# A change to a kernel

A Trainium2 kernel in raw Bass. Each change is traced through the code before it is run; then its result is given, and at the end why.

## The inputs

From the reference program:

~~~python
D_MODEL = 1024
BATCH = 1
SEQ = 512
DEPTH = 1
CHUNK = 64
Q_BLOCK = 128
HEAD_DIM = 64
FOX_HEADS = D_MODEL // 2 // HEAD_DIM
RWKV_HEADS = D_MODEL // 2 // HEAD_DIM
FOX_WIDTH = FOX_HEADS * HEAD_DIM
RWKV_WIDTH = RWKV_HEADS * HEAD_DIM
MIX_WIDTH = FOX_WIDTH + RWKV_WIDTH
DECAY_LORA = 64
AAA_LORA = 64
GATE_LORA = 160
D_FF = ((8 * D_MODEL // 3 + 255) // 256) * 256
NORM_EPS = 1e-6
LNX_EPS = 64e-5
FOX_COLS = 3 * FOX_WIDTH + FOX_HEADS
RWKV_COLS = 3 * RWKV_WIDTH + DECAY_LORA + AAA_LORA + GATE_LORA
W_IN_COLS = FOX_COLS + RWKV_COLS
HG_HEADS = 8
HG_DK = 128
HG_DV = 128
HG_CHUNK = 64
RET_HEADS = 4
RET_DK = 256
RET_DV = 512
RET_CHUNK = 128
ROPE_BASE = 10000.0
PEER_HEADS = 8
PEER_NKEYS = 128
PEER_N_EXPERTS = PEER_NKEYS * PEER_NKEYS
PEER_QDIM = 256
PEER_HALF = PEER_QDIM // 2
PEER_TOPK = 16
PEER_BLOCK = 128
IN_WIDTH = (2 * HG_HEADS * HG_DK + 2 * HG_HEADS * HG_DV + 2 * RET_HEADS * RET_DK
            + 2 * RET_HEADS * RET_DV + 2 * D_MODEL)
def setup_inputs(seed=0):
    out = dict(first_inputs(seed))
    for name, value in second_inputs(seed + 1).items():
        if name != "x":
            out[name + "_2"] = value
    return out
def setup_inputs(seed=0):
    import zlib
    import numpy as np
    out = dict(_drawn_inputs(seed))
    spreads = {}
    factors = {'rwkv_w_up': 8.0,
     'rwkv_ln_w': 2.92,
     'rwkv_ln_b': 2.941,
     'ffn_norm_post': 3.296,
     'norm_mix_w_2': 3.634,
     'hg_norm_w_2': 22.739,
     'norm_ffn_w_2': 29.352,
     'final_norm_w_2': 7.695}
    for name, (base, spread) in spreads.items():
        noise = np.random.default_rng([zlib.crc32(name.encode()), seed]).standard_normal(out[name].shape)
        drawn = base * np.exp(spread * noise) if base else spread * noise
        out[name] = __import__('jax').numpy.asarray(drawn.astype(out[name].dtype))
    for name, factor in factors.items():
        out[name] = (out[name] * factor).astype(out[name].dtype)
    return out
~~~

## The kernel

This version passes the check below. Parts that the changes do not touch are left out, as marked.

~~~python
from contextlib import ExitStack
import numpy as np
import concourse.bass as bass
from concourse import mybir
ALU = mybir.AluOpType
ACT = mybir.ActivationFunctionType
AX = mybir.AxisListType
F32 = mybir.dt.float32
F32R = mybir.dt.float32r
U32 = mybir.dt.uint32
P = 128
T = 512
D = 1024
KD = D // P
TT = T // P
C = 64
NCH = T // C
HD = 64
NPAIR = 4
FF = 2816
KF = FF // P
HG_H, HG_D = 8, 128
RET_H, RET_DK, RET_DV = 4, 256, 512
PEER_H, PEER_K, NKEY = 8, 16, 128
TG = 32
NTG = T // TG
JG = 8
NJG = NKEY // JG
RING = 4
NBANK = 4
MID = C // 2 - 1
NEG = -1.0e30
E_HALF = float(np.exp(-0.5))
N_FOX = 13
N_RW = 14
B_FOX = 0
B_RW = B_FOX + N_FOX
B_WOUT = B_RW + N_RW
B_FFN = B_WOUT + KD
B_DOWN = B_FFN + 2 * KF
B_HG = B_DOWN + 3 * KD
B_RET = B_HG + 4 * HG_H
B_MERGE = B_RET + 12 * RET_H
B_WOUT2 = B_MERGE + 5 * KD
B_PQ = B_WOUT2 + KD
B_U = B_PQ + 2 * PEER_H
B_V = B_U + NKEY
N_BLOCKS = B_V + NKEY
NU_ROUTE = 12
NU_GATES = 4
NU_REST = NKEY - NU_ROUTE * TT - NU_GATES * NTG
N_LOADED = -(-N_BLOCKS // RING) * RING
B_S = B_U + NU_ROUTE * TT
LEAD = 2
NHOT = 4
PARAMS = [("attn_pre", 8), ("attn_post", 8), ("mu", 15), ("w0", 4), ("a0", 4), ("k_k", 4), ("k_a", 4),
# ... lines 57 to 59 left out
PCOL, NPAR = {}, 0
# ... lines 61 to 63 left out
CONSTS = [("ident", 128), ("ones", 128), ("bones", 128), ("bmean", 128), ("strict_T", 128),
          ("strict", 128), ("incl_T", 128), ("neg", 128), ("iota", 128), ("reset", 512)]
CCOL, NCST = {}, 0
# ... lines 67 to 70 left out
    def __init__(self, eng, sem):
        self.eng, self.sem, self.n, self.loop = eng, sem, 0, 0
    def go(self, ins):
        self.n += 1
        ins.then_inc(self.sem, 1)
    def sync(self):
        self.eng.wait_ge(self.sem, self.n + self.loop)
    def __call__(self, ins):
        self.go(ins)
        self.sync()
    def enter(self, it, per, count):
        self.loop, self.at, self.per, self.count = it * per, self.n, per, count
    def leave(self):
        assert self.n - self.at == self.per, (self.n - self.at, self.per)
        self.n = self.at + self.per * self.count
        self.loop = 0
def build(nc, xt, par_d, cst_d, sel_d, rot_d, rmask_d, small_d, keys_d, wstream, gates_d, hidden_d, out):
    with ExitStack() as ctx:
        def sb(name, shape, dt=F32):
            return ctx.enter_context(nc.sbuf_tensor(name, shape, dt))
        def sem(name):
            return ctx.enter_context(nc.semaphore(name))
        NT = 75
        arena = sb("arena", [P, NT, T])
        base = nc.sbuf_base - NT * T * 4
        def over(name, first, tiles, dt=F32R):
            return nc.alloc_sbuf_tensor_at(name, [P, tiles, T], dt, offset=base + first * T * 4)
# ... lines 98 to 109 left out
        ring = sb("ring", [P, RING, D])
        ring_lo = nc.alloc_sbuf_tensor_at("ring_lo", [P, RING, D], F32R, offset=nc.sbuf_base - RING * D * 4)
        ring_hi = sb("ring_hi", [P, RING, D], F32R)
        par = sb("par", [P, NPAR])
        cst = sb("cst", [P, NCST])
        bank = [ctx.enter_context(nc.psum_tensor(f"bank{b}", [P, 512], F32)) for b in range(8)]
# ... lines 116 to 119 left out
        def tile(i):
            return arena[:, i, :]
        def cc(name):
            a, w = CCOL[name]
            return cst[:, a:a + w]
        def pp(name, i=0):
            return par[:, PCOL[name] + i:PCOL[name] + i + 1]
        def mask4(name):
            return cc(name).unsqueeze(1).to_broadcast([P, 4, 128])
        def small(a, n, dt=None):
            ap = arena[:, 64:68, :].rearrange("p a b -> p (a b)")[:, a:a + n]
            return ap if dt is None else ap.bitcast(dt)
# ... lines 132 to 142 left out
        def v4(ap):
            return ap.rearrange("p (g t) -> p g t", g=4)
        def ch(ap):
            return ap.rearrange("p (c t) -> p c t", t=C)
        loaded = [sem(f"loaded{r}") for r in range(RING)]
        block_used = sem("block_used")
        evac = sem("evac")
        in_x = [sem(f"in_x{i}") for i in range(4)]
        in_par, in_cst, in_small = sem("in_par"), sem("in_cst"), sem("in_small")
# ... lines 152 to 156 left out
        fc_z, fc_ln = sem("forget_z"), sem("forget_ln")
        cum_ready, exp_ready, hg_exp = sem("decays_cumulated"), sem("decays_exp"), sem("hg_chunk_decays")
        lb_ready = sem("lower_bound")
        tk_sub, tk_exp = sem("route_shifted"), sem("route_exp")
        w_split = sem("weights_split")
        split_hi = sem("split_hi")
        u_hi, u_lo = sem("expert_hi"), sem("expert_split")
        scaled = sem("scaled")
        hi_ready = sem("hi_ready")
        xs_ready = sem("xs_ready")
# ... lines 167 to 169 left out
        shifted = sem("shifted")
# ... lines 171 to 187 left out
        def xr(k):
            return xres[:, k, :]
        XS = [(xs[:, k, :], xs[:, KD + k, :]) for k in range(KD)]
        XG = [(xg[:, k, :], xg[:, KD + k, :]) for k in range(KD)]
        GW = [[(gw[:, 16 * (1 - b) + j, :], gw[:, 16 * (1 - b) + JG + j, :]) for j in range(JG)] for b in range(2)]
        HID = [(hid[:, k, :], hid[:, KF + k, :]) for k in range(KF)]
        OHL = [(o_hi[k // 8][:, k % 8, :], o_lo[k // 8][:, k % 8, :]) for k in range(24)]
        TA, TR, TB, TK = 0, 4, 8, 12
        Q0, K0, VF0, VT0 = 16, 20, 24, 28
        RR, RK, RV, LAT, GL, GFT, RAW = 32, 36, 40, 44, 45, 46, 47
        DTMP = 49
        RA, LW, RG, KKT, BON, OF = 50, 54, 58, 24, 66, 62
        DT4, RT4 = (48, 49, 24, 25), 66
        EL = 16
        MA, MB, MK, MV = 16, 20, 24, 28
        WT, U0, UU, SH = 32, 36, 54, 50
        HS = [[40, 41, 42, 43, 44, 45, 46, 47], [48, 49, 70, 71, 72, 73, 74, 50]]
        ORW = 66
        SMALL, SELT = 72, 70
        PT0, PR0 = 66, 68
        NORM = [(60, 62, 63), (66, 68, 69), (66, 68, 16), (16, 18, 19), (16, 18, 19), (16, 18, 19), (32, 34, 35)]
        SUMS = [4, 4, 4, 4, 4, 4, 0]
        MO = [None, 24, None, 66]
        YY = 36
        MS = [(40, 41), (42, 43), (44, 45), (46, 47), (48, 49), (70, 71), (72, 73), (16, 17)]
        GND, GNS, GNR = 40, 44, 70
        HGT = dict(F=16, LF=17, K=18, CU=19, CC=20, EP=21, EM=22, I=23, G=24, Q=25, KD=26, QD=27, IT=28, KT=29,
                   AM=30, SQ=31, RT=32, R2=33, X=34, S=lambda c: tile(35 + c // 4)[:, (c % 4) * P:(c % 4 + 1) * P])
        OHG, ORET = 51, 59
        RTT = dict(Q=16, K=18, VF=20, QR=24, KR=26, VT=28, AM=32, T=32, SQ=36, RT=37, R2=38, G=39, COS=43, MASK=45)
        MRG, MGT = 16, 24
        WO2 = 27
        PQ, PSUB = 32, 28
        PST, PBIG, PTT = 48, 20, 28
        UT = 72
        GBUF = 32
        HV, GV, OUT = 32, 48, 40
        RW_PE, RW_ACT, RW_DVE = 28, 16, 12
        block = ctx.enter_context(nc.Block())
        @block.sync
        def _(sp):
            sp.wait_ge(in_x[2], 16)
            for r in range(RING):
                sp.dma_start(ring[:, r, :], wstream[r]).then_inc(loaded[r], 16)
            with sp.Fori(1, N_BLOCKS // RING) as i:
                for r in range(RING):
                    sp.wait_ge(block_used, i * RING + (r + 1 - RING))
                    sp.dma_start(ring[:, r, :], wstream[bass.ds(i * RING + r, 1)].rearrange("a p n -> (a p) n")
                                 ).then_inc(loaded[r], 16)
            for n in range(N_BLOCKS // RING * RING, N_BLOCKS):
                sp.wait_ge(block_used, n + 1 - RING)
                sp.dma_start(ring[:, n % RING, :], wstream[n]).then_inc(loaded[n % RING], 16)
            sp.wait_ge(out_ready, KD)
            sp.dma_start(out.rearrange("(k p) t -> p k t", p=P), arena[:, OUT:OUT + KD, :]).then_inc(stored, 16)
            sp.wait_ge(stored, 16)
        @block.tensor
        def _(pe):
            st = Steps(pe, pe_s)
            def ready(n, it=0, per=0):
                if n < B_S:
                    pe.wait_ge(w_split, it * per + (n + 1))
                else:
                    pe.wait_ge(u_lo, it * per + (n - B_S + 1))
            def three(out_, n, k, x, start, stop):
                wh, wl = ring_hi[:, n % RING, k * P:(k + 1) * P], ring_lo[:, n % RING, k * P:(k + 1) * P]
                pe.matmul(out_, wh, x[0], start=start, stop=False, skip_group_check=True)
                pe.matmul(out_, wh, x[1], start=False, stop=False, skip_group_check=True)
                return pe.matmul(out_, wl, x[0], start=False, stop=stop, skip_group_check=True)
            def product(q, blocks, rhs, it=0, per_q=0, per_n=0, chunk_wait=None):
                if q >= NBANK:
                    pe.wait_ge(evac, it * per_q + q - NBANK + 1)
                k = 0
                total = sum(c for _, c in blocks)
                for n, c in blocks:
                    ready(n, it, per_n)
                    for j in range(c):
                        if chunk_wait is not None:
                            chunk_wait(k)
                        mm = three(bank[q % NBANK][:, :], n, j, rhs[k], k == 0, k == total - 1)
                        k += 1
                    mm.then_inc(block_used, 1)
            def norm_sum(i, k):
                pe.wait_ge(sq_ready, KD * i + k + 1)
                mm = pe.matmul(bank[SUMS[i]][:, :], cc("ones"), tile(NORM[i][0] + k % 2), start=(k == 0), stop=(k == KD - 1),
                               skip_group_check=True)
                mm.then_inc(sq_used if k < KD - 1 else sum_ready, 1)
            def norm_sums(i, parts):
                for k in range(parts):
                    norm_sum(i, k)
            pe.wait_ge(in_cst, 16)
            norm_sums(0, KD)
            def xs_chunks(u):
                return lambda k: pe.wait_ge(xs_ready, KD * u + k + 1)
            for n in range(N_FOX):
                product(n, [(n, KD)], XS, chunk_wait=xs_chunks(0) if n == 0 else None)
            q = N_FOX + N_RW
            def rw_quarter(i):
                n, part = N_FOX + i // 4, i % 4
                if part == 0:
                    pe.wait_ge(evac, n - 1)
                    ready(n)
                for k in (2 * part, 2 * part + 1):
                    mm = three(bank[n % 2][:, :], n, k, XS[k], k == 0, k == KD - 1)
                if part == 3:
                    mm.then_inc(block_used, 1)
            for s in range(TT):
                pe.wait_ge(evac, N_FOX)
                for m in range(NPAIR):
                    tr = pe.transpose(bank[4 + s][:, m * P:(m + 1) * P], tile(VF0 + m)[:, s * P:(s + 1) * P], cc("ident"))
# ... lines 297 to 348 left out
            def head_sums(b, m, src):
                for t in range(TT):
                    mm = pe.matmul(bank[b][:, t * 8 + 2 * m:t * 8 + 2 * m + 2], src[:, t * P:(t + 1) * P],
                                   cc("bones").rearrange("p (e d) -> p e d", e=2)[:, :, 0], start=True, stop=True,
                                   skip_group_check=True)
                return mm
            def spread(first, banks):
                for m in range(NPAIR):
                    for t in range(TT):
                        mm = pe.transpose(bank[banks[m]][:, t * P:(t + 1) * P], tile(first + t)[:, m * P:(m + 1) * P], cc("ident"))
                return mm
# ... lines 360 to 447 left out
            def head_scores(h, k):
                m, e = h // 2, h % 2
                rows = slice(e * HD, (e + 1) * HD)
                for g in range(TT):
                    cols = slice(g * P, (g + 1) * P)
                    mm = pe.matmul(bank[2 * e + k][:, cols], tile((TK, TB)[k] + m)[rows, cols], tile(TR + m)[rows, cols],
                                   start=True, stop=True, skip_group_check=True)
                mm.then_inc(rw_pe, 1)
# ... lines 456 to 546 left out
            H_ = HGT
# ... lines 548 to 552 left out
                    tr = pe.transpose(bank[4][:, g * P:(g + 1) * P], tile(H_["I"])[:, g * P:(g + 1) * P], cc("ident"))
# ... lines 554 to 556 left out
                    tr = pe.transpose(bank[5][:, g * P:(g + 1) * P], tile(H_["KD"])[:, g * P:(g + 1) * P], cc("ident"))
# ... lines 558 to 560 left out
                    mm = pe.matmul(bank[6][:, cols], tile(H_["KD"])[:, cols], tile(H_["QD"])[:, cols],
                                   start=True, stop=True, skip_group_check=True)
# ... lines 563 to 583 left out
            R_ = RTT
# ... lines 585 to 587 left out
                def v_by_token(s):
                    if s >= 2:
                        pe.wait_ge(rt_act, h * 9 + s - 1)
                    else:
                        pe.wait_ge(evac, h * 12 + q + 8)
                    for j in range(4):
                        tr = pe.transpose(bank[4 + 3 * (s % 2)][:, j * P:(j + 1) * P], tile(R_["VF"] + j)[:, s * P:(s + 1) * P],
                                          cc("ident"))
                    tr.then_inc(rt_pe, 1)
                def scores(s):
                    if s == 0:
                        pe.wait_ge(rt_dve, h * 12 + 1 + 4)
                    if s >= 2:
                        pe.wait_ge(rt_dve, h * 12 + 1 + 4 + s - 1)
                    b = bank[5 + s % 2]
                    n = T - s * P
                    for j in range(2):
                        mm = pe.matmul(b[:, 0:n], tile(R_["KR"] + j)[:, s * P:(s + 1) * P], tile(R_["QR"] + j)[:, s * P:T],
                                       start=(j == 0), stop=(j == 1))
                    mm.then_inc(rt_pe, 1)
# ... lines 608 to 716 left out
        def _(act):
            st = Steps(act, act_s)
            def A(out_, in_, f, **kw):
                return act.activation(out_, in_, f, **kw)
            act.dma_start(par[:, :], par_d).then_inc(in_par, 16)
            act.dma_start(cst[:, :], cst_d).then_inc(in_cst, 16)
            for i in range(4):
                act.dma_start(xres[:, 2 * i:2 * i + 2, :], xt.rearrange("(k p) t -> p k t", p=P)[:, 2 * i:2 * i + 2, :]
                              ).then_inc(in_x[i], 16)
            act.dma_start(arena[:, SMALL:SMALL + 3, :], small_d).then_inc(in_small, 16)
            act.dma_start(arena[32:40, SELT:SELT + 2, :].rearrange("p a b -> p (a b)"), sel_d).then_inc(in_small, 16)
            act.wait_ge(in_par, 16)
            def norm_square(i, k, src):
                if k >= 2:
                    act.wait_ge(sq_used, (KD - 1) * i + k - 1)
                elif i:
                    act.wait_ge(root_used, i)
                A(tile(NORM[i][0] + k % 2), src(k), ACT.Square).then_inc(sq_ready, 1)
            def norm_root(i):
                act.wait_ge(sum_ready, i + 1)
                A(tile(NORM[i][0]), bank[SUMS[i]][:, :], ACT.Sqrt, scale=1.0 / D, bias=pp("eps")).then_inc(root_ready, 1)
            def norm_squares(i, src, first_wait):
                for k in range(KD):
                    first_wait(k)
                    norm_square(i, k, src)
                norm_root(i)
            def xs_hi(src, wait):
                for k in range(KD):
                    wait(k)
                    A(XS[k][0], src(k), ACT.Copy).then_inc(hi_ready, 1)
            def norm_hi(i, count):
                xs_hi(lambda k: tile(NORM[i][2] + k % 2), lambda k: act.wait_ge(scaled, count + k + 1))
            norm_squares(0, xr, lambda k: act.wait_ge(in_x[k // 2], 16))
            norm_hi(0, 0)
            for n in range(N_FOX):
                act.wait_ge(block_used, n + 1)
                A(tile((Q0 + n, K0 + n - 4, RAW, VF0 + n - 9)[0 if n < 4 else 1 if n < 8 else 2 if n == 8 else 3]),
                  bank[n % NBANK][:, :], ACT.Copy).then_inc(evac, 1)
                if n == 10:
                    act.wait_ge(shifted, 1)
                    act.wait_ge(fc_z, 1)
                    z = arena[32:40, BON + 1, :]
                    st(A(z, z, ACT.Exp, scale=-1.0))
                    A(z, z, ACT.Ln, bias=1.0).then_inc(fc_ln, 1)
            q = N_FOX + N_RW
            for s in range(TT):
                act.wait_ge(vt_ready, s + 1)
                A(tile(VT0 + s), bank[4 + s][:, :], ACT.Copy).then_inc(vt_out, 1)
            units = [(h, t) for h in range(8) for t in range(TT)]
            def fox_exp(u):
                h, t = units[u]
                n = (t + 1) * P
                act.wait_ge(fmax, u + 1)
                if u >= 2:
                    act.wait_ge(ft_ready, u - 1)
                A(tile(PR0 + u % 2)[:, 0:n], bank[4 + u % 2][:, 0:n], ACT.Exp, scale=0.125, bias=stat[:, 32 + u:33 + u],
                  accum_out=stat[:, 64 + u % 32:65 + u % 32]).then_inc(fexp, 1)
            def fox_copy(u):
                h, t = units[u]
                n = (t + 1) * P
                act.wait_ge(ft_ready, u + 1)
                if u >= 2:
                    act.wait_ge(fo_ready, u - 1)
                A(tile(PT0 + u % 2)[:, 0:n], bank[6 + u % 2][:, 0:n], ACT.Copy).then_inc(ft_out, 1)
                if h % 2 == 1 and t == TT - 1:
                    act.wait_ge(fo_ready, u + 1)
                    m = h // 2
                    A(tile(OF + m), bank[2 + m % 2][:, :], ACT.Copy).then_inc(fo_out, 1)
            fox_exp(0)
            for u in range(len(units)):
                if u + 1 < len(units):
                    fox_exp(u + 1)
                fox_copy(u)
                if u % 2 == 1 and u < 2 * N_RW:
                    n = N_FOX + u // 2
                    act.wait_ge(block_used, n + 1)
                    if n >= 14:
                        act.wait_ge(shifted, n - 13)
                    A(tile(RAW + n % 2), bank[n % 2][:, :], ACT.Copy).then_inc(evac, 1)
            act.wait_ge(shifted, N_RW + 1)
            A(tile(LAT)[0:64, :], tile(LAT)[0:64, :], ACT.Tanh).then_inc(rw_act, 1)
            A(tile(GL), tile(GL), ACT.Sigmoid).then_inc(rw_act, 1)
            A(tile(GFT)[0:32, :], tile(GFT)[0:32, :], ACT.Sigmoid).then_inc(rw_act, 1)
            for m in range(NPAIR):
                act.wait_ge(rw_pe, 3 * m + 1)
                A(tile(LW + m), bank[0][:, :], ACT.Sigmoid, bias=pp("w0", m)).then_inc(rw_act, 1)
                act.wait_ge(rw_pe, 3 * m + 2)
                A(tile(RA + m), bank[1][:, :], ACT.Sigmoid, bias=pp("a0", m)).then_inc(rw_act, 1)
                act.wait_ge(rw_pe, 3 * m + 3)
                A(tile(RG + m), bank[2][:, :], ACT.Copy).then_inc(rw_act, 1)
# ... lines 807 to 855 left out
            act.wait_ge(rw_pe, bp + 8)
            A(roots[:, 0, :], bank[4][:, 0:TT * 8], ACT.Sqrt, scale=1.0 / HD, bias=pp("ln_eps")).then_inc(rw_act, 1)
            for k in range(4):
                act.wait_ge(rw_dve, bd + 4 + k + 1)
                A(XS[4 + k][0], tile(ORW + k), ACT.Copy).then_inc(hi_ready, 1)
            for k in range(KD):
                act.wait_ge(block_used, B_WOUT + 4 * (k // 4) + 2 + k % 4 // 2 + 1)
                A(tile(MO[1] + k), bank[q % NBANK][:, :], ACT.Copy).then_inc(evac, 1)
                q += 1
                act.wait_ge(evac, q)
                norm_square(1, k, lambda k: tile(MO[1] + k))
            norm_root(1)
            norm_squares(2, xr, lambda k: act.wait_ge(resid_ready, k + 1))
            norm_hi(2, KD)
            with act.Fori(0, KF // 2) as i:
                for j in range(4):
                    act.wait_ge(block_used, i * 4 + B_FFN + j + 1)
                    act.wait_ge(ffn_pair, i * 2 + j // 2 + 1)
                    A(gu[:, j, :], bank[(q + j) % NBANK][:, :], ACT.Silu if j % 2 == 0 else ACT.Copy).then_inc(evac, 1)
            q += 2 * KF
            act.wait_ge(ffn_pair, KF + 2)
            for k in range(KD):
                act.wait_ge(block_used, B_DOWN + 3 * (k + 1))
                A(tile(MO[3] + k), bank[q % NBANK][:, :], ACT.Copy).then_inc(evac, 1)
                q += 1
                act.wait_ge(evac, q)
                norm_square(3, k, lambda k: tile(MO[3] + k))
            norm_root(3)
            norm_squares(4, xr, lambda k: act.wait_ge(resid_ready, KD + k + 1))
            H_ = HGT
            act.dma_start(arena[:, RTT["COS"]:RTT["COS"] + 2, :], rot_d).then_inc(in_rot, 16)
            act.dma_start(arena[:, RTT["MASK"]:RTT["MASK"] + 4, :], rmask_d).then_inc(in_rot, 16)
            act.wait_ge(lb_ready, 1)
            A(lbt[:, 1:3, :], lbt[:, 1:3, :], ACT.Exp).then_inc(lb_ready, 1)
            norm_hi(4, 2 * KD)
            with act.Fori(0, HG_H) as h:
                act.wait_ge(block_used, h * 4 + B_HG + 1)
                A(tile(H_["F"]), bank[q % NBANK][:, :], ACT.Sigmoid).then_inc(evac, 1)
                act.wait_ge(hg_dve, h * 6 + 2)
                A(tile(H_["LF"]), tile(H_["F"]), ACT.Ln).then_inc(hg_act, 1)
                act.wait_ge(hg_dve, h * 6 + 3)
                A(dch[:, 4, 0:NCH], ch(tile(H_["CU"]))[:, :, MID], ACT.Exp).then_inc(hg_exp, 1)
                A(tile(H_["EP"]), tile(H_["CC"]), ACT.Exp).then_inc(hg_exp, 1)
                A(tile(H_["EM"]), tile(H_["CC"]), ACT.Exp, scale=-1.0).then_inc(hg_act, 1)
                for j, dst in ((1, "I"), (2, "Q")):
                    act.wait_ge(block_used, h * 4 + B_HG + j + 1)
                    A(tile(H_[dst]), bank[(q + j) % NBANK][:, :], ACT.Copy).then_inc(evac, 1)
                act.wait_ge(hg_pe, h * 6 + 1)
                A(tile(H_["IT"]), bank[4][:, :], ACT.Copy).then_inc(hg_act, 1)
# ... lines 905 to 914 left out
            R_ = RTT
# ... lines 916 to 940 left out
            def merged_hi(k):
                act.wait_ge(mg_dve, k + 1)
                A(XS[k][0], tile(MRG + k), ACT.Copy).then_inc(hi_ready, 1)
# ... lines 944 to 955 left out
            for k in range(KD):
                act.wait_ge(block_used, B_WOUT2 + k + 1)
                A(tile(WO2 + k), bank[q % NBANK][:, :], ACT.Copy).then_inc(evac, 1)
                q += 1
                act.wait_ge(resid_ready, 2 * KD + k + 1)
                A(XG[k][0], xr(k), ACT.Copy, scale=pp("ffn_norm", k)).then_inc(xg_hi, 1)
                norm_square(5, k, xr)
            norm_root(5)
            act.dma_start(arena[:, PSUB:PSUB + 4, :].rearrange("p a b -> p (a b)"), keys_d).then_inc(in_keys, 16)
            norm_hi(5, 3 * KD)
            q += 2 * PEER_H
            for t in range(TT):
                for b in range(4):
                    act.wait_ge(tk_pe, 4 * t + b + 1)
                    A(tile(PST + 4 * t + b), bank[4 + b][:, :], ACT.Copy).then_inc(tk_act, 1)
            def gelu(n, b, j, it=0, per=0):
                act.wait_ge(block_used, it * per + n + 1)
                act.wait_ge(hst[j % 2], it * (8 * per) + (16 * (j // 2) + 16))
                A(tile(UT + j % 2), bank[b % NBANK][:, :], ACT.Gelu_apprx_tanh).then_inc(evac, 1)
                act.wait_ge(evac, it * per + b + 1)
                act.dma_start(hidden_d[bass.ds(it * per + j, 1)].rearrange("a p n -> (a p) n"), tile(UT + j % 2)
                              ).then_inc(hst[j % 2], 16)
# ... lines 978 to 990 left out
            def expert_hi(n, it=0, per=0):
                r = n % RING
                act.wait_ge(loaded[r], it * (4 * per) + 16 * (n // RING + 1))
                A(ring_hi[:, r, :], ring[:, r, :], ACT.Copy).then_inc(u_hi, 1)
# ... lines 995 to 1017 left out
            def load(g, it=0):
                b = g % 2
                if g > 1:
                    act.wait_ge(ex_lo, it * 2 * JG + (g - 1) * JG)
                act.dma_start(arena[:, HV + 8 * b:HV + 8 * b + 8, :], hv[:, bass.ds(it * 2 * JG + g * JG, JG), :]
                              ).then_inc(gld[b], 16)
                act.dma_start(arena[:, GV + 8 * b:GV + 8 * b + 8, :].rearrange("p a b -> p (a b)").rearrange(
                    "p (g n) -> p g n", g=NTG), gv[:, 0:NTG, bass.ds(it * (2 * JG * TG) + g * (JG * TG), JG * TG)]
                              ).then_inc(gld[b], 16)
            def gated_hi(g, j, it=0):
                act.wait_ge(ex_prod, it * 2 * JG + g * JG + j + 1)
                A(GW[g % 2][j][0], tile(HV + 8 * (g % 2) + j), ACT.Copy).then_inc(ex_hi, 1)
# ... lines 1030 to 1048 left out
            def v_feed(g, it=0):
                for b in range(JG):
                    expert_hi(B_V + JG * g + b + LEAD, it, 2 * JG)
                    gated_hi(g + 1, b, it)
# ... lines 1053 to 1061 left out
            for b in range(JG - LEAD):
                expert_hi(N_BLOCKS - JG + LEAD + b)
            norm_squares(6, xr, lambda k: act.wait_ge(resid_ready, 3 * KD + k + 1))
        @block.gpsimd
        def _(pool):
            one = cst[:, CCOL["ones"][0]:CCOL["ones"][0] + 1].to_broadcast([P, D])
            def split(r, n, it, hi_done, lo_done):
                pool.wait_ge(loaded[r], it * 16 + 16)
                pool.tensor_tensor(ring_hi[:, r, :], ring[:, r, :], one, ALU.mult).then_inc(hi_done, 1)
                pool.wait_ge(hi_done, n + 1)
                pool.tensor_tensor(ring_lo[:, r, :], ring[:, r, :], ring_hi[:, r, :].bitcast(F32), ALU.subtract
                                   ).then_inc(lo_done, 1)
            pool.wait_ge(in_cst, 16)
            for r in range(RING):
                split(r, r, 0, split_hi, w_split)
            with pool.Fori(1, B_S // RING) as i:
                for r in range(RING):
                    split(r, i * RING + r, i, split_hi, w_split)
            for n in range(B_S // RING * RING, B_S):
                split(n % RING, n, n // RING, split_hi, w_split)
            for n in range(B_S, B_S + LEAD):
                split(n % RING, n - B_S, n // RING, u_hi, u_lo)
        @block.vector
        def _(ve):
            st = Steps(ve, dve_s)
            TSM, TTN, STT, CP = ve.tensor_scalar, ve.tensor_tensor, ve.scalar_tensor_tensor, ve.tensor_copy
            def xs_lo(u, src, k, done=None):
                ve.wait_ge(hi_ready, KD * u + k + 1)
                TTN(XS[k][1], src(k), XS[k][0].bitcast(F32), ALU.subtract).then_inc(xs_ready, 1)
            def norm_root(i):
                ve.wait_ge(root_ready, i + 1)
                ve.reciprocal(tile(NORM[i][1]), tile(NORM[i][0])).then_inc(root_used, 1)
                ve.wait_ge(root_used, i + 1)
            def norm_add(i, gain, src):
                norm_root(i)
                st.go(STT(src(0), src(0), pp(gain, 0), tile(NORM[i][1]), ALU.mult, ALU.mult))
                for k in range(KD):
                    st.sync()
                    if k + 1 < KD:
                        st.go(STT(src(k + 1), src(k + 1), pp(gain, k + 1), tile(NORM[i][1]), ALU.mult, ALU.mult))
                    TTN(xr(k), xr(k), src(k), ALU.add).then_inc(resid_ready, 1)
            def norm_scale(i, gain, u, count):
                norm_root(i)
                dst = lambda k: tile(NORM[i][2] + k % 2)
                for k in range(KD + 1):
                    if k < KD:
                        if k >= 2:
                            ve.wait_ge(xs_ready, KD * u + k - 1)
                        STT(dst(k), xr(k), pp(gain, k), tile(NORM[i][1]), ALU.mult, ALU.mult).then_inc(scaled, 1)
                    if k:
                        ve.wait_ge(scaled, count + k)
                        xs_lo(u, dst, k - 1)
            for x in in_x:
                ve.wait_ge(x, 16)
            ve.wait_ge(in_par, 16)
            ve.wait_ge(in_cst, 16)
            norm_scale(0, "attn_pre", 0, 0)
            dests = [GFT, LAT, GL] + [RR + i for i in range(4)] + [RK + i for i in range(4)] + [RV + i for i in range(4)]
            def shift(n, i):
                ve.wait_ge(evac, n + 1)
                raw, d = tile(RAW + n % 2), tile(DTMP)
                mu = pp("mu", i)
                st.go(TTN(d[:, 1:T], raw[:, 0:T - 1], raw[:, 1:T], ALU.subtract))
                st(TSM(d[:, 0:1], raw[:, 0:1], -1.0, None, ALU.mult))
                STT(tile(dests[i]), d, mu, raw, ALU.mult, ALU.add).then_inc(shifted, 1)
                ve.wait_ge(shifted, i + 1)
            shift(8, 0)
            z, a = arena[32:40, BON, :], arena[32:40, BON + 1, :]
            st(TSM(z, tile(GFT)[32:40, :], par[32:40, PCOL["f_bias"]:PCOL["f_bias"] + 1], None, ALU.add))
            st(TSM(a, z, -1.0, None, ALU.mult))
            TTN(a, a, z, ALU.max).then_inc(fc_z, 1)
            ve.wait_ge(fc_ln, 1)
            st(TSM(z, z, 0.0, None, ALU.min))
            st(TTN(z, z, a, ALU.subtract))
            st(ve.tensor_tensor_scan(tile(GFT)[32:40, :], cst[32:40, CCOL["ones"][0]:CCOL["ones"][0] + 1].to_broadcast([8, T]), z,
                                     0.0, ALU.mult, ALU.add))
            ve.wait_ge(in_small, 32)
            st.go(CP(selr[32:40, :, :], arena[32:40, SELT:SELT + 2, :]))
            st.go(CP(maskr[:, 0, 0:P], cc("ident")))
            st.go(CP(maskr[:, 0, P:2 * P], cc("neg")))
            st(CP(cumr[32:40, 0, :], tile(GFT)[32:40, :]))
            TTN(cumr[32:40, 1, :], tile(GFT)[32:40, :], cumr[32:40, 0, :].bitcast(F32), ALU.subtract).then_inc(fc_ready, 1)
            ve.wait_ge(fc_ready, 1)
            units = [(h, t) for h in range(8) for t in range(TT)]
            def fox_max(u):
                n = (units[u][1] + 1) * P
                ve.wait_ge(fs_ready, u + 1)
                st(ve.tensor_reduce(stat[:, u:u + 1], bank[4 + u % 2][:, 0:n], AX.X, ALU.max))
                TSM(stat[:, 32 + u:33 + u], stat[:, u:u + 1], -0.125, None, ALU.mult).then_inc(fmax, 1)
            def fox_norm(u):
                n = (units[u][1] + 1) * P
                ve.wait_ge(fexp, u + 1)
                st(ve.reciprocal(stat[:, u:u + 1], stat[:, 64 + u:65 + u]))
                TSM(tile(PR0 + u % 2)[:, 0:n], tile(PR0 + u % 2)[:, 0:n], stat[:, u:u + 1], None, ALU.mult).then_inc(fnorm, 1)
# ... lines 1156 to 1162 left out
            def inverse_roots(first, n):
                st(ve.reciprocal(roots[:, 1, :], roots[:, 0, :]))
                CP(arena[:, first:first + TT, :].rearrange("p t (h d) -> p (t h) d", h=8),
                   roots[:, 1, :].unsqueeze(2).to_broadcast([P, TT * 8, HD])).then_inc(rw_inv, 1)
                ve.wait_ge(rw_inv_out, n)
# ... lines 1168 to 1224 left out
            def mask_scores(h, k):
                ve.wait_ge(rw_pe, bp + 4 * h + ((1, 2) if h == NCH - 1 else (1, 3))[k])
                TTN(v4(tile(MS[h][k])), v4(bank[2 * (h % 2) + k][:, :]), mask4("incl_T"), ALU.mult).then_inc(rw_dve, 1)
# ... lines 1228 to 1259 left out
            for m in range(NPAIR):
                ve.wait_ge(rw_pe, bp + m + 1)
                TTN(tile(GND + m), tile(YY + m), bank[4 + m][:, :], ALU.subtract).then_inc(rw_dve, 1)
            ve.wait_ge(rw_act, ba + 5)
            inverse_roots(GNR, 2)
# ... lines 1265 to 1268 left out
            for k in range(4, KD):
                xs_lo(1, lambda k: tile(ORW + k - 4), k)
            norm_add(1, "attn_post", lambda k: tile(MO[1] + k))
            norm_scale(2, "ffn_pre", 2, KD)
            ve.sem_inc(ffn_pair, 2)
            q = N_FOX + N_RW + KD
            with ve.Fori(0, KF // 2) as i:
                st.enter(i, 4, KF // 2)
                for j in range(2):
# ... lines 1278 to 1282 left out
                    st(CP(hi, gu[:, 4 + j, :]))
                    TTN(lo, gu[:, 4 + j, :], hi.bitcast(F32), ALU.subtract).then_inc(ffn_pair, 1)
                st.leave()
            q += 2 * KF
            norm_add(3, "ffn_post", lambda k: tile(MO[3] + k))
            st(TTN(lbt[:, 0, :], par[:, PCOL["lb0"]:PCOL["lb0"] + 8], par[:, PCOL["lb1"]:PCOL["lb1"] + 8], ALU.max))
            st(TTN(lbt[:, 1, :], par[:, PCOL["lb0"]:PCOL["lb0"] + 8], lbt[:, 0, :], ALU.subtract))
            TTN(lbt[:, 2, :], par[:, PCOL["lb1"]:PCOL["lb1"] + 8], lbt[:, 0, :], ALU.subtract).then_inc(lb_ready, 1)
            ve.wait_ge(lb_ready, 2)
            st(TTN(lbt[:, 2, :], lbt[:, 1, :], lbt[:, 2, :], ALU.add))
            st(ve.reciprocal(lbt[:, 2, :], lbt[:, 2, :]))
            st(TTN(lbt[:, 0, :], lbt[:, 1, :], lbt[:, 2, :], ALU.mult))
            TSM(lbt[:, 1, :], lbt[:, 0, :], -1.0, 1.0, ALU.mult, ALU.add).then_inc(hg_dve, 1)
            ve.wait_ge(hg_dve, 1)
            norm_scale(4, "mix_norm", 3, 2 * KD)
            q += KD
            H_ = HGT
            with ve.Fori(0, HG_H) as h:
# ... lines 1301 to 1311 left out
                st.go(TTN(tile(H_["KD"]), tile(H_["K"]), tile(H_["EM"]), ALU.mult))
# ... lines 1313 to 1340 left out
            R_ = RTT
# ... lines 1342 to 1385 left out
            for k in range(KD):
                ve.wait_ge(evac, q + 1)
                q += 1
                TTN(xr(k), xr(k), tile(WO2 + k), ALU.add).then_inc(resid_ready, 1)
                ve.wait_ge(xg_hi, k + 1)
                STT(XG[k][1], xr(k), pp("ffn_norm", k), XG[k][0].bitcast(F32), ALU.mult, ALU.subtract).then_inc(xg_ready, 1)
            norm_root(5)
            normed = lambda k: tile(NORM[5][2] + k % 2)
            for k in range(2 * PEER_H):
                ve.wait_ge(block_used, B_PQ + k + 1)
                TTN(tile(PQ + k), bank[q % NBANK][:, :], tile(NORM[5][1]), ALU.mult).then_inc(evac, 1)
                q += 1
                if k < KD:
                    if k >= 2:
                        ve.wait_ge(xs_ready, 5 * KD + k - 1)
                    STT(normed(k), xr(k), pp("ffn_norm", k), tile(NORM[5][1]), ALU.mult, ALU.mult).then_inc(scaled, 1)
                if 1 <= k <= KD:
                    ve.wait_ge(scaled, 3 * KD + k)
                    xs_lo(5, normed, k - 1)
            io16 = cst[:, CCOL["iota"][0]:CCOL["iota"][0] + 16]
            big = lambda i: arena[:, PBIG + 4 * i:PBIG + 4 * i + 4, :].rearrange("p a b -> p (a b)")
            for t in range(TT):
# ... lines 1408 to 1454 left out
            def expert_lo(n, it=0, per=0):
                r = n % RING
                ve.wait_ge(u_hi, it * per + (n - B_S + 1))
                TTN(ring_lo[:, r, :], ring[:, r, :], ring_hi[:, r, :].bitcast(F32), ALU.subtract).then_inc(u_lo, 1)
# ... lines 1459 to 1477 left out
            def gated(g, j, it=0):
                b = g % 2
                if j == 0:
                    ve.wait_ge(gld[b], it * 32 + 32 * (g // 2 + 1))
                gates = arena[:, GV + 8 * b:GV + 8 * b + 8, :].rearrange("p a b -> p (a b)").rearrange(
                    "p (g j t) -> p g j t", g=NTG, j=JG)
                h = tile(HV + 8 * b + j).rearrange("p (g t) -> p g t", g=NTG)
                TTN(h, h, gates[:, :, j, :], ALU.mult).then_inc(ex_prod, 1)
            def gated_lo(g, j, it=0):
                b = g % 2
                ve.wait_ge(ex_hi, it * 2 * JG + g * JG + j + 1)
                TTN(GW[b][j][1], tile(HV + 8 * b + j), GW[b][j][0].bitcast(F32), ALU.subtract).then_inc(ex_lo, 1)
# ... lines 1490 to 1500 left out
            def v_feed(g, it=0):
                for b in range(JG):
                    expert_lo(B_V + JG * g + b + LEAD, it, 2 * JG)
                    gated(g + 1, b, it)
                    gated_lo(g + 1, b, it)
# ... lines 1506 to 1517 left out
def _tiles(w, order=None):
    k, n = w.shape
    return w.reshape(k // P, P, n // P, P).transpose(2, 1, 0, 3).reshape(n // P, P, k)
def _constants():
# ... lines 1522 to 1524 left out
    c = {
        "ident": np.eye(P), "ones": np.ones((P, P)), "bones": same, "bmean": same / HD,
        "strict_T": same & lower.T, "strict": same & lower, "incl_T": same & ~lower,
        "neg": np.where(i[:, None] >= i[None, :], 0.0, NEG), "iota": np.tile(i, (P, 1)),
        "reset": np.tile((np.arange(T) % C != 0), (P, 1)),
# ... lines 1530 to 1588 left out
def kernel(**inputs):
# ... lines 1590 to 1605 left out
    args = [nc.dram_tensor(n, v.shape, F32, kind="ExternalInput").ap() for n, v in arrays.items()]
    gates = nc.dram_tensor("gates", (NTG, P, NKEY * TG), F32, kind="Internal").ap()
    hidden = nc.dram_tensor("hidden", (NKEY, P, T), F32, kind="Internal").ap()
    out = nc.dram_tensor("out_t", (D, T), F32, kind="ExternalOutput").ap()
# ... lines 1610 to 1613 left out
~~~

## The check

Each version is built for the chip and then run in the instruction-level simulator with its race detector on. The run must end, and the outputs must be finite and agree with the reference within bounds. A version can fail by a data race, a semaphore race, a deadlock, NaN or inf, wrong values, a read of memory that it has not written, or a refusal by the build. The simulator fills memory that was never written with NaN and refuses most reads of bytes that still belong to an earlier tile.

## Change 1, to the kernel above

~~~diff
--- before.py
+++ after.py
@@ -205,7 +205,7 @@
         ORW = 66
         SMALL, SELT = 72, 70
         PT0, PR0 = 66, 68
-        NORM = [(60, 62, 63), (66, 68, 69), (66, 68, 16), (16, 18, 19), (16, 18, 19), (16, 18, 19), (32, 34, 35)]
+        NORM = [(60, 65, None), (66, 68, 69), (66, 68, 16), (16, 18, 19), (16, 18, 19), (16, 18, 19), (32, 34, 35)]
         SUMS = [4, 4, 4, 4, 4, 4, 0]
         MO = [None, 24, None, 66]
         YY = 36
@@ -226,7 +226,7 @@
         block = ctx.enter_context(nc.Block())
         @block.sync
         def _(sp):
-            sp.wait_ge(in_x[2], 16)
+            sp.wait_ge(in_x[1], 16)
             for r in range(RING):
                 sp.dma_start(ring[:, r, :], wstream[r]).then_inc(loaded[r], 16)
             with sp.Fori(1, N_BLOCKS // RING) as i:
@@ -274,12 +274,13 @@
             def norm_sums(i, parts):
                 for k in range(parts):
                     norm_sum(i, k)
-            pe.wait_ge(in_cst, 16)
-            norm_sums(0, KD)
             def xs_chunks(u):
                 return lambda k: pe.wait_ge(xs_ready, KD * u + k + 1)
             for n in range(N_FOX):
                 product(n, [(n, KD)], XS, chunk_wait=xs_chunks(0) if n == 0 else None)
+                if n == 0:
+                    pe.wait_ge(in_cst, 16)
+                    norm_sums(0, KD)
             q = N_FOX + N_RW
             def rw_quarter(i):
                 n, part = N_FOX + i // 4, i % 4
@@ -719,10 +720,10 @@
             def A(out_, in_, f, **kw):
                 return act.activation(out_, in_, f, **kw)
             act.dma_start(par[:, :], par_d).then_inc(in_par, 16)
-            act.dma_start(cst[:, :], cst_d).then_inc(in_cst, 16)
             for i in range(4):
                 act.dma_start(xres[:, 2 * i:2 * i + 2, :], xt.rearrange("(k p) t -> p k t", p=P)[:, 2 * i:2 * i + 2, :]
                               ).then_inc(in_x[i], 16)
+            act.dma_start(cst[:, :], cst_d).then_inc(in_cst, 16)
             act.dma_start(arena[:, SMALL:SMALL + 3, :], small_d).then_inc(in_small, 16)
             act.dma_start(arena[32:40, SELT:SELT + 2, :].rearrange("p a b -> p (a b)"), sel_d).then_inc(in_small, 16)
             act.wait_ge(in_par, 16)
@@ -746,18 +747,18 @@
                     A(XS[k][0], src(k), ACT.Copy).then_inc(hi_ready, 1)
             def norm_hi(i, count):
                 xs_hi(lambda k: tile(NORM[i][2] + k % 2), lambda k: act.wait_ge(scaled, count + k + 1))
-            norm_squares(0, xr, lambda k: act.wait_ge(in_x[k // 2], 16))
-            norm_hi(0, 0)
-            for n in range(N_FOX):
-                act.wait_ge(block_used, n + 1)
-                A(tile((Q0 + n, K0 + n - 4, RAW, VF0 + n - 9)[0 if n < 4 else 1 if n < 8 else 2 if n == 8 else 3]),
-                  bank[n % NBANK][:, :], ACT.Copy).then_inc(evac, 1)
-                if n == 10:
-                    act.wait_ge(shifted, 1)
-                    act.wait_ge(fc_z, 1)
-                    z = arena[32:40, BON + 1, :]
-                    st(A(z, z, ACT.Exp, scale=-1.0))
-                    A(z, z, ACT.Ln, bias=1.0).then_inc(fc_ln, 1)
+            for k in range(KD):
+                act.wait_ge(in_x[k // 2], 16)
+                A(XS[k][0], xr(k), ACT.Copy, scale=pp("attn_pre", k)).then_inc(hi_ready, 1)
+            act.wait_ge(loaded[0], 16)
+            A(ring_hi[:, 0, :], ring[:, 0, :], ACT.Copy).then_inc(split_hi, 1)
+            for k in range(KD):
+                norm_square(0, k, xr)
+            norm_root(0)
+            act.wait_ge(fc_z, 1)
+            z = arena[32:40, BON + 1, :]
+            st(A(z, z, ACT.Exp, scale=-1.0))
+            A(z, z, ACT.Ln, bias=1.0).then_inc(fc_ln, 1)
             q = N_FOX + N_RW
             for s in range(TT):
                 act.wait_ge(vt_ready, s + 1)
@@ -787,12 +788,6 @@
                 if u + 1 < len(units):
                     fox_exp(u + 1)
                 fox_copy(u)
-                if u % 2 == 1 and u < 2 * N_RW:
-                    n = N_FOX + u // 2
-                    act.wait_ge(block_used, n + 1)
-                    if n >= 14:
-                        act.wait_ge(shifted, n - 13)
-                    A(tile(RAW + n % 2), bank[n % 2][:, :], ACT.Copy).then_inc(evac, 1)
             act.wait_ge(shifted, N_RW + 1)
             A(tile(LAT)[0:64, :], tile(LAT)[0:64, :], ACT.Tanh).then_inc(rw_act, 1)
             A(tile(GL), tile(GL), ACT.Sigmoid).then_inc(rw_act, 1)
@@ -866,7 +861,7 @@
                 norm_square(1, k, lambda k: tile(MO[1] + k))
             norm_root(1)
             norm_squares(2, xr, lambda k: act.wait_ge(resid_ready, k + 1))
-            norm_hi(2, KD)
+            norm_hi(2, 0)
             with act.Fori(0, KF // 2) as i:
                 for j in range(4):
                     act.wait_ge(block_used, i * 4 + B_FFN + j + 1)
@@ -887,7 +882,7 @@
             act.dma_start(arena[:, RTT["MASK"]:RTT["MASK"] + 4, :], rmask_d).then_inc(in_rot, 16)
             act.wait_ge(lb_ready, 1)
             A(lbt[:, 1:3, :], lbt[:, 1:3, :], ACT.Exp).then_inc(lb_ready, 1)
-            norm_hi(4, 2 * KD)
+            norm_hi(4, KD)
             with act.Fori(0, HG_H) as h:
                 act.wait_ge(block_used, h * 4 + B_HG + 1)
                 A(tile(H_["F"]), bank[q % NBANK][:, :], ACT.Sigmoid).then_inc(evac, 1)
@@ -962,7 +957,7 @@
                 norm_square(5, k, xr)
             norm_root(5)
             act.dma_start(arena[:, PSUB:PSUB + 4, :].rearrange("p a b -> p (a b)"), keys_d).then_inc(in_keys, 16)
-            norm_hi(5, 3 * KD)
+            norm_hi(5, 2 * KD)
             q += 2 * PEER_H
             for t in range(TT):
                 for b in range(4):
@@ -1065,15 +1060,17 @@
         @block.gpsimd
         def _(pool):
             one = cst[:, CCOL["ones"][0]:CCOL["ones"][0] + 1].to_broadcast([P, D])
-            def split(r, n, it, hi_done, lo_done):
+            def split(r, n, it, hi_done, lo_done, first=0):
                 pool.wait_ge(loaded[r], it * 16 + 16)
                 pool.tensor_tensor(ring_hi[:, r, :], ring[:, r, :], one, ALU.mult).then_inc(hi_done, 1)
                 pool.wait_ge(hi_done, n + 1)
+                if first:
+                    pool.wait_ge(lo_done, first)
                 pool.tensor_tensor(ring_lo[:, r, :], ring[:, r, :], ring_hi[:, r, :].bitcast(F32), ALU.subtract
                                    ).then_inc(lo_done, 1)
             pool.wait_ge(in_cst, 16)
-            for r in range(RING):
-                split(r, r, 0, split_hi, w_split)
+            for r in range(1, RING):
+                split(r, r, 0, split_hi, w_split, r)
             with pool.Fori(1, B_S // RING) as i:
                 for r in range(RING):
                     split(r, i * RING + r, i, split_hi, w_split)
@@ -1111,30 +1108,43 @@
                     if k:
                         ve.wait_ge(scaled, count + k)
                         xs_lo(u, dst, k - 1)
-            for x in in_x:
-                ve.wait_ge(x, 16)
             ve.wait_ge(in_par, 16)
+            for k in range(KD):
+                ve.wait_ge(hi_ready, k + 1)
+                STT(XS[k][1], xr(k), pp("attn_pre", k), XS[k][0].bitcast(F32), ALU.mult, ALU.subtract).then_inc(xs_ready, 1)
+            ve.wait_ge(split_hi, 1)
+            TTN(ring_lo[:, 0, :], ring[:, 0, :], ring_hi[:, 0, :].bitcast(F32), ALU.subtract).then_inc(w_split, 1)
             ve.wait_ge(in_cst, 16)
-            norm_scale(0, "attn_pre", 0, 0)
+            norm_root(0)
+            def normed(n, out_, b):
+                ve.wait_ge(block_used, n + 1)
+                TTN(out_, b[:, :], tile(NORM[0][1]), ALU.mult).then_inc(evac, 1)
             dests = [GFT, LAT, GL] + [RR + i for i in range(4)] + [RK + i for i in range(4)] + [RV + i for i in range(4)]
             def shift(n, i):
-                ve.wait_ge(evac, n + 1)
                 raw, d = tile(RAW + n % 2), tile(DTMP)
                 mu = pp("mu", i)
+                normed(n, raw, bank[n % NBANK if n < N_FOX else n % 2])
+                ve.wait_ge(evac, n + 1)
                 st.go(TTN(d[:, 1:T], raw[:, 0:T - 1], raw[:, 1:T], ALU.subtract))
                 st(TSM(d[:, 0:1], raw[:, 0:1], -1.0, None, ALU.mult))
                 STT(tile(dests[i]), d, mu, raw, ALU.mult, ALU.add).then_inc(shifted, 1)
                 ve.wait_ge(shifted, i + 1)
+            for n in range(8):
+                normed(n, tile(Q0 + n), bank[n % NBANK])
             shift(8, 0)
             z, a = arena[32:40, BON, :], arena[32:40, BON + 1, :]
             st(TSM(z, tile(GFT)[32:40, :], par[32:40, PCOL["f_bias"]:PCOL["f_bias"] + 1], None, ALU.add))
             st(TSM(a, z, -1.0, None, ALU.mult))
             TTN(a, a, z, ALU.max).then_inc(fc_z, 1)
+            for n in range(9, 11):
+                normed(n, tile(VF0 + n - 9), bank[n % NBANK])
             ve.wait_ge(fc_ln, 1)
             st(TSM(z, z, 0.0, None, ALU.min))
             st(TTN(z, z, a, ALU.subtract))
             st(ve.tensor_tensor_scan(tile(GFT)[32:40, :], cst[32:40, CCOL["ones"][0]:CCOL["ones"][0] + 1].to_broadcast([8, T]), z,
                                      0.0, ALU.mult, ALU.add))
+            for n in range(11, N_FOX):
+                normed(n, tile(VF0 + n - 9), bank[n % NBANK])
             ve.wait_ge(in_small, 32)
             st.go(CP(selr[32:40, :, :], arena[32:40, SELT:SELT + 2, :]))
             st.go(CP(maskr[:, 0, 0:P], cc("ident")))
@@ -1269,7 +1279,7 @@
             for k in range(4, KD):
                 xs_lo(1, lambda k: tile(ORW + k - 4), k)
             norm_add(1, "attn_post", lambda k: tile(MO[1] + k))
-            norm_scale(2, "ffn_pre", 2, KD)
+            norm_scale(2, "ffn_pre", 2, 0)
             ve.sem_inc(ffn_pair, 2)
             q = N_FOX + N_RW + KD
             with ve.Fori(0, KF // 2) as i:
@@ -1294,7 +1304,7 @@
             st(TTN(lbt[:, 0, :], lbt[:, 1, :], lbt[:, 2, :], ALU.mult))
             TSM(lbt[:, 1, :], lbt[:, 0, :], -1.0, 1.0, ALU.mult, ALU.add).then_inc(hg_dve, 1)
             ve.wait_ge(hg_dve, 1)
-            norm_scale(4, "mix_norm", 3, 2 * KD)
+            norm_scale(4, "mix_norm", 3, KD)
             q += KD
             H_ = HGT
             with ve.Fori(0, HG_H) as h:
@@ -1390,7 +1400,7 @@
                 ve.wait_ge(xg_hi, k + 1)
                 STT(XG[k][1], xr(k), pp("ffn_norm", k), XG[k][0].bitcast(F32), ALU.mult, ALU.subtract).then_inc(xg_ready, 1)
             norm_root(5)
-            normed = lambda k: tile(NORM[5][2] + k % 2)
+            query_in = lambda k: tile(NORM[5][2] + k % 2)
             for k in range(2 * PEER_H):
                 ve.wait_ge(block_used, B_PQ + k + 1)
                 TTN(tile(PQ + k), bank[q % NBANK][:, :], tile(NORM[5][1]), ALU.mult).then_inc(evac, 1)
@@ -1398,10 +1408,10 @@
                 if k < KD:
                     if k >= 2:
                         ve.wait_ge(xs_ready, 5 * KD + k - 1)
-                    STT(normed(k), xr(k), pp("ffn_norm", k), tile(NORM[5][1]), ALU.mult, ALU.mult).then_inc(scaled, 1)
+                    STT(query_in(k), xr(k), pp("ffn_norm", k), tile(NORM[5][1]), ALU.mult, ALU.mult).then_inc(scaled, 1)
                 if 1 <= k <= KD:
-                    ve.wait_ge(scaled, 3 * KD + k)
-                    xs_lo(5, normed, k - 1)
+                    ve.wait_ge(scaled, 2 * KD + k)
+                    xs_lo(5, query_in, k - 1)
             io16 = cst[:, CCOL["iota"][0]:CCOL["iota"][0] + 16]
             big = lambda i: arena[:, PBIG + 4 * i:PBIG + 4 * i + 4, :].rearrange("p a b -> p (a b)")
             for t in range(TT):
~~~

### Trace

1. Hunks in order:
- `NORM[0]` becomes `(60, 65, None)`: squares stay in tiles 60/61, the reciprocal moves to tile 65.
- sync: the first ring loads wait for `in_x[1]` instead of `in_x[2]`.
- PE: `norm_sums(0, KD)` and the `in_cst` wait move behind product 0 (bank 4).
- ACT: `cst` is loaded after x. ACT writes `XS[k][0]` from `xr(k)*attn_pre`, writes `ring_hi[:, 0, :]` and increments `split_hi`, then does the squares and root. The 13 fox evacuations and 14 interleaved RWKV evacuations leave ACT.
- ACT/VE: the `scaled` bases become 0, KD and 2*KD.
- Pool: slot 0's first split is removed; slots 1 to 3 gain a wait on `w_split`.
- VE: raw low halves of x, `ring_lo` slot 0, then `normed` evacuating PSUM times tile 65 into 16..27 and RAW. The later lambda is renamed `query_in`.

2. Is the algebra unchanged? The weights contract over channels, while the inverse root depends only on the token column. `cc("ones")` gives every output partition the same column sum. Multiplying a product [P,T] by `tile(NORM[0][1])` is therefore the same scale applied later. The low half, `xr*gain - hi`, matches `hi = xr*gain` rounded to F32R. The shift still works on scaled RAW columns. The algebra holds.

3. Who holds tile 65? VE writes it in `norm_root(0)` and reads it through n=26. `OF = 62` makes `OF+3 = 65`, written by ACT only at m=3, which is u=31, after `fo_ready >= 32`. Tiles 62..64 are written at u=7, 15, 23, so the old reciprocal slot 62 would have been overwritten. The last RWKV shift's placement is in unprinted lines; in the old ACT loop its evacuation came after unit 27. VE runs a shift to its closing `ve.wait_ge(shifted, i + 1)` before later fox norms, so the write at u=31 follows if that placement stands. The addresses of `cumr`, `selr` and `maskr` are in lines left out.

4. Startup dependencies, for a cycle. ACT waits in_par and in_x, and gives hi_ready 1..8. VE answers with xs_ready 1..8. ACT waits `loaded[0] >= 16`, which sync supplies after in_x[1]. VE waits split_hi 1 and gives w_split 1. PE product 0 needs w_split 1 and xs_ready 8, then increments block_used. The squares alternate tiles 60/61, with `sq_used` waits from k=2. sum_ready 1 leads to root_ready 1 and then root_used 1. VE then evacuates n=0 and gives evac 1. PE product 4 waits evac 1 and product 12 waits evac 9. fc_z comes from VE after shift(8), ACT answers with fc_ln, and VE meanwhile evacuates 9 and 10. No cycle appears.

5. Banks with evacuation moved. n=13 uses bank 1, last used by n=9 (evac 10), and PE waits evac 12. n=14 uses bank 0 after n=12 and waits evac 13. n=15 reuses bank 1 and waits evac 14, given by VE for n=13. The middle trip n=20 waits evac 19, given for n=18 on bank 0; the last, n=26, waits 25, given for n=24. Each `normed` waits `block_used >= n+1`, attached to the last matmul. Its VE operands are one PSUM tensor and one SBUF tensor, which is legal. RAW is rewritten only after the previous shift's completion wait. Bank 4's root read by ACT precedes root_ready, hence evac 13, hence the first transpose.

6. Renumbering. `scaled` loses 8 increments. Norm 2 uses 1..8, norm 4 uses 9..16, norm 5 uses 17..24. ACT bases 0, 8, 16 agree with VE bases 0, 8 and `2 * KD + k`. hi_ready and xs_ready still receive 8 each for u=0, so the later bases 1, 2, 3, 4, 5 stand.

7. Slot 0 on `w_split`: VE gives 1. Pool's `split(1, 1, 0, split_hi, w_split, 1)` waits `lo_done >= 1` before its low-half write, so Pool's value 2 follows VE's value 1. Slots 2 and 3 wait 2 and 3. PE's `ready(0)` can be met only by VE's increment. That semaphore is ordered.

8. Does `split_hi` have the same protection? There are two incrementers:
- ACT: `A(ring_hi[:, 0, :], ring[:, 0, :], ACT.Copy).then_inc(split_hi, 1)`, after 8 x copies and `loaded[0]`.
- Pool, r=1: `pool.wait_ge(loaded[r], it * 16 + 16)`, then `tensor_tensor(ring_hi[:, r, :], ...).then_inc(hi_done, 1)`.

Before that first Pool increment stand only in_cst >= 16 and loaded[1] >= 16. Both are DMA completions. The new wait `if first: pool.wait_ge(lo_done, first)` stands after the increment, not before it. Neither DMA completion depends on ACT's write of ring_hi slot 0: cst is issued at the top of ACT's queue, and loaded[1] is issued by sync after in_x[1].

9. Who waits on it? VE: `ve.wait_ge(split_hi, 1)`, then reads `ring_hi[:, 0, :]`. Value 1 is reached by whichever of ACT or Pool finishes first. VE has seen hi_ready 8, but that increment precedes ACT's ring_hi copy in ACT's queue and says nothing about the copy being complete. If Pool's slot 1 finishes first, VE subtracts an unwritten ring_hi slot 0. The Trainium skill's overview page says engines run in parallel and are ordered only through semaphores, and nothing else orders this pair.

10. Does Pool's own wait repair it? `pool.wait_ge(hi_done, n + 1)` with n=1 needs 2, so both increments: sound for Pool, but too late for VE. In the former code all split_hi increments came from Pool, each followed by its wait, so the count named one writer. That property is gone only for the first two increments; r=2 waits 3, and i=1, r=0 waits 5, after both have landed.

11. Slot 0's second use: Pool i=1 waits loaded[0] >= 32, behind block_used 1, behind w_split 1. ACT's and VE's reads of the raw slot are finished by then.

12. Weighing: tiles, banks, counts and deadlock checks close on the printed lines. The fault is VE's wait for split_hi 1, which unordered ACT and Pool increments can meet. The slot 0 ring_hi read is consequently unordered too, but the root is the semaphore, and the increments are unordered on every schedule. A semaphore race is forecast, with a data race on ring_hi as the nearest alternative.

Verdict before the run: it fails with a semaphore race (chance of passing: 7 in 100).

### Result

The version failed with a semaphore race.

~~~text
SemaphoreRace: Pool (I-9950) increments semaphore 131:split_hi from 1 to 2 and is not ordered after DVE (I-10041)'s wait for it >= 1, which can be met by Activation (I-7969) (incremented it to 1) and also by this update: on hardware the wait may pass after either.
~~~

## Trying a fix

Steps 8 and 9 found this fault. DVE's `ve.wait_ge(split_hi, 1)` (I-10041) can be met by Activation (I-7969) or by Pool's slot 1 increment (I-9950). The repair must put Pool's increment after Activation's, so Pool waits for `split_hi` 1 before its first high half.

~~~diff
--- before.py
+++ after.py
@@ -1063,4 +1063,6 @@
             def split(r, n, it, hi_done, lo_done, first=0):
                 pool.wait_ge(loaded[r], it * 16 + 16)
+                if first:
+                    pool.wait_ge(hi_done, first)
                 pool.tensor_tensor(ring_hi[:, r, :], ring[:, r, :], one, ALU.mult).then_inc(hi_done, 1)
                 pool.wait_ge(hi_done, n + 1)
~~~

For r=1 Pool now waits for `split_hi` 1 before it increments, so only Activation can supply 1, and Pool's increment follows the one DVE counts. Slots 2 and 3 wait for 2 and 3, already reached. Activation needs only the input loads and `loaded[0]`, so no cycle arises. The remaining risk is a fault hidden behind this one, most likely in the moved evacuations, whose placement in the attention loop is partly left out. Chance of passing: 83 in 100.

The patched version passed the check.

The run confirms that the added wait removes the race; no chip ran it. It cures the fault: Pool's counts now follow Activation's. "The repair must put Pool's increment after Activation's" is too strong: a separate semaphore for slot 0's high half, with Pool's counts adjusted, would serve without that order. Moving the existing `lo_done` wait above the high-half write would also serve, and it too puts Pool's increment after Activation's, through DVE's wait. Under the patch Pool's slot 1 high half can no longer run beside Activation's first copies. Its waits at slots 2 and 3 add nothing.

## Why change 1 failed

An increment that a wait for a count did not count, but that could meet it in place of one it counted, must be ordered after the wait, or after the increments that the wait counted. The check's message reports that Pool's increment is not ordered after DVE's wait, which either Activation's increment or Pool's can meet. Before the change Pool alone incremented `split_hi` and waited after each increment, so the count named one write. On a chip, where the Trainium skill's architecture overview has engines running in parallel, DVE may subtract an unwritten `ring_hi` slot 0, and block 0 gets a wrong low half (not run).

The trace in hindsight. The forecast was right, and steps 8 and 9 decided it. Step 10 correctly keeps Pool's wait for 2 out of the fault. Step 11 claims too much for the failing version: ACT's read of the raw slot 0 comes before `w_split` 1 only through the faulty wait. Had Pool's increment met that wait, the refill that sync issues after `block_used` 1 would not have been ordered behind ACT's read. The patched version restores that order too. Step 3 rested on the unprinted placement of the last RWKV shift and on unprinted buffer addresses; the patched version keeps tile 65 and passed, so the run raised no objection to them. The data race on `ring_hi` named as the alternative is the same missing order, and the patch removes it as well.

To carry over. When one slot's work moves to another engine but keeps the shared count, check whether the remaining engine's first increment can satisfy a wait meant for the moved one; a wait placed after that increment does not protect it.
